# A change to a kernel

A Trainium2 kernel in Tile. Each change is traced through the code before it is run; then its result is given, and at the end why.

## The inputs

From the reference program:

~~~python
D_MODEL = 1024
BATCH = 1
SEQ = 512
DEPTH = 2
GRID_W = 64
CTX_LEN = 256
N_MIXERS = 2
N_ATTN_LAYERS = (DEPTH + 1) // 2
N_SSD_LAYERS = DEPTH // 2
EPS = 1e-6
HEAD_DIM = 64
N_HEADS = D_MODEL // HEAD_DIM
N_KV_HEADS = N_HEADS // 4
GQA_GROUP = N_HEADS // N_KV_HEADS
Q_DIM = N_HEADS * HEAD_DIM
KV_DIM = N_KV_HEADS * HEAD_DIM
QKV_DIM = Q_DIM + 2 * KV_DIM
Q_BLOCK = 128
ROPE_THETA = 10000.0
ROPE_AXIS_DIM = HEAD_DIM // 2
D_INNER = 2 * D_MODEL
SSM_HEAD_DIM = 64
N_SSM_HEADS = D_INNER // SSM_HEAD_DIM
N_SSM_GROUPS = 8
HEADS_PER_GROUP = N_SSM_HEADS // N_SSM_GROUPS
D_STATE = 128
D_CONV = 5
CHUNK = 128
GN = N_SSM_GROUPS * D_STATE
CONV_DIM = D_INNER + 2 * GN
SSD_IN_DIM = D_INNER + CONV_DIM + 2 * N_SSM_HEADS
D_FF = 2816
FFN_CONV = 3
kernel_name = "hybrid_gqa_ssd_prefix_dit_block"
~~~

The reference program's inputs, by name, type and shape:

~~~text
x: float32 [1, 512, 1024]
c: float32 [1, 1024]
ctx: float32 [1, 256, 1024]
c_ctx: float32 [1024]
ada_w: float32 [2, 1024, 6144]
ada_b: float32 [2, 6144]
norm_mix_w: float32 [2, 1024]
norm_ffn_w: float32 [2, 1024]
attn_w_qkv: float32 [1, 1024, 1536]
attn_q_norm: float32 [1, 64]
attn_k_norm: float32 [1, 64]
attn_w_o: float32 [1, 1024, 1024]
ssd_w_in: float32 [1, 1024, 6208]
ssd_conv_w: float32 [1, 5, 4096]
ssd_conv_b: float32 [1, 4096]
ssd_dt_bias_f: float32 [1, 8, 4]
ssd_dt_bias_b: float32 [1, 8, 4]
ssd_a_log_f: float32 [1, 8, 4]
ssd_a_log_b: float32 [1, 8, 4]
ssd_d: float32 [1, 8, 4]
ssd_norm_w: float32 [1, 2048]
ssd_w_out: float32 [1, 2048, 1024]
ffn_w_up: float32 [2, 1024, 5632]
ffn_conv_w: float32 [2, 3, 2816]
ffn_conv_b: float32 [2, 2816]
ffn_w_down: float32 [2, 2816, 1024]
~~~

## The kernel

This version passes the check below. Parts that the changes do not touch are left out, as marked.

~~~python
from contextlib import ExitStack
import numpy as np
import concourse.bass as bass
from concourse import mybir
P = 128
F32 = mybir.dt.float32
F32R = mybir.dt.float32r
AF = mybir.ActivationFunctionType
ALU = mybir.AluOpType
AX = mybir.AxisListType
PSUM = bass.MemoryType.PSUM
D = 1024
KT = D // P
L = 512
C = 256
T = L + C
HD = 64
NH = 16
NKV = 4
FF = 2816
NFT = FF // P
EPS = 1e-6
PC = {}
_n = 0
def _col(name, n):
    global _n
    PC[name] = _n
    _n += n
# ... lines 29 to 45 left out
NPAR = _n
CST_IDENT, CST_BLK, CST_SEL, CST_COS, CST_SIN = 0, 128, 130, 132, 132 + L
NCST = 132 + 2 * L
class Ctx:
    pass
def t3(g, name, dt=F32, n=T):
    return g.t3p.tile([P, n], dt, tag="t3", bufs=g.n3, name=name)
def t4(g, name, dt=F32):
    return g.p.tile([P, 1024], dt, tag="t4", bufs=10, name=name)
def _r(ap):
    return ap.bitcast(F32)
def split(g, src, hi, lo, lo_engine="dve", pin=False):
    nc = g.nc
    keep = g.tc.keep_in_program_order if pin else lambda i: i
    keep(nc.scalar.copy(hi, src))
    eng = nc.vector if lo_engine == "dve" else nc.gpsimd
    keep(eng.tensor_tensor(lo, src, _r(hi), ALU.subtract))
def load_w(g, dram, lo_engine="dve", pin=False):
    st = t4(g, "wst")
    wh = t4(g, "wh", F32R)
    wl = t4(g, "wl", F32R)
    g.nc.sync.dma_start(st, dram)
    split(g, st, wh, wl, lo_engine=lo_engine, pin=pin)
    return wh, wl
def mm3(g, w, outs, first, last):
    wh, wl = w
    mm = g.nc.tensor.matmul
    for out, (ah, al) in outs:
        mm(out, wh, ah, start=first, stop=False)
        mm(out, wh, al, start=False, stop=False)
    for out, (ah, al) in outs:
        mm(out, wl, ah, start=False, stop=last)
def ada(g, src, layer, chunks, m0, nm, big=True):
    nc = g.nc
    cols = nm * len(chunks) * P
    per = (1024 if big else T) // cols
    st = []
    for k0 in range(0, KT, per):
        n = min(per, KT - k0)
        t = t4(g, "wada") if big else t3(g, "wada")
        t = t[:, : n * cols]
        nc.sync.dma_start(t, src[:, k0 * cols : (k0 + n) * cols])
        st += [t[:, k * cols : (k + 1) * cols] for k in range(n)]
    yield 0
    ps = Bank(g, "ps_ada")
    n = cols // 4
    for k in range(KT):
        for j in range(4):
            nc.tensor.matmul(ps[32 * j : 32 * j + 32, 0:n], g.sc32[:, k, :], st[k][:, j * n : (j + 1) * n],
                             start=k == 0, stop=k == KT - 1)
    tr = g.t3p.tile([P, 512], F32, tag="t2", bufs=6, name="ada_tr")[:, 0:n]
    nc.vector.transpose(tr, ps[:, 0:n])
    yield BREAK
    tr = tr.rearrange("p (a m r) -> p a m r", a=len(chunks), r=32)
    for i, ch in enumerate(chunks):
        modulation(g, tr[:, i, :, 0:2], layer, ch, m0, nm)
    yield BREAK
def modulation(g, ps, layer, ch, m0, nm, nv=2):
    nc = g.nc
    c0 = PC[f"adab{layer}"] + ch * KT + m0
    md = g.mod[layer][ch][:, m0 : m0 + nm, :nv]
    nc.vector.tensor_tensor(md, ps, g.par[:, c0 : c0 + nm].unsqueeze(2).broadcast_to([P, nm, nv]), ALU.add)
    if ch in (1, 4):
        n0 = PC[("nmix" if ch == 1 else "nffn") + str(layer)] + m0
        nc.vector.scalar_tensor_tensor(g.moda[layer][ch][:, m0 : m0 + nm, :nv], md, 1.0,
                                       g.par[:, n0 : n0 + nm].unsqueeze(2).broadcast_to([P, nm, nv]),
                                       ALU.add, ALU.mult)
def ada_dve(g):
    nc = g.nc
    cb = g.t3p.tile([P, 2 * D], F32, name="cb")
    nc.sync.dma_start(cb, g.I["cflat"].broadcast_to([P, 2 * D]))
    follow(g, nc.scalar.activation(cb, cb, AF.Silu))
    for layer, ch, nv in [(0, 5, 2)] + [(1, ch, 2 if ch < 2 else 1) for ch in range(6)]:
        md = g.mod[layer][ch]
        for m in range(KT):
            w = g.t3p.tile([P, D], F32, tag="wada", bufs=3, name="wada")
            nc.sync.dma_start(w, g.I["adaT"][(ch + 1 if layer else 0) * KT + m])
            for v in range(nv):
                junk = g.t3p.tile([P, D], F32, tag="junk", bufs=1, name="junk")
# ... lines 125 to 128 left out
BREAK = object()
class Fill:
    def __init__(self):
        self.q, self.cool, self.left = [], {}, 0.0
    def add(self, gen):
        self.q.append(gen)
    def run(self, us):
        self.left = min(self.left, 0.0) + us
        self.cool = {g: n - 1 for g, n in self.cool.items() if n > 1}
        for g in list(self.q):
            while self.left > 0 and g not in self.cool:
                r = next(g, None)
                if r is None:
                    self.q.remove(g)
                    break
                if r is BREAK:
                    self.cool[g] = 3
                    self.left -= 1.0
                else:
                    self.left -= r
    def require(self, gen):
        for _ in gen:
            pass
        if gen in self.q:
            self.q.remove(gen)
    def drain(self):
        for g in self.q:
            for _ in g:
                pass
        self.q = []
def follow(g, bi):
    if g.last_act is not None:
        g.tc.add_manual_dep(bi.ins, g.last_act.ins.name, mybir.DependencyInfo(
            mybir.DependencyClass.NoSync, mybir.DependencyReason.DATA), reason="order of tables")
    g.last_act = bi
def ln_exp(g):
    follow(g, g.nc.scalar.preload_act_table_set("natural_log_exp_and_others"))
def rstd_rows(g, sq, n, cols, width, name, bank):
    nc = g.nc
    c = cols.shape[-1]
    nt = n // P
    ps = bank(f"ss{name}")
    for t in range(nt):
        nc.tensor.matmul(ps[:, t * c : (t + 1) * c], sq[:, t * P : (t + 1) * P], cols, start=True, stop=True)
    small = lambda nm: g.p.tile([P, nt * c], F32, tag="rst", bufs=8, name=nm)
    a, y, u = small("rsa"), small("rsy"), small("rsu")
    nc.vector.tensor_scalar(a, ps[:, : nt * c], 1.0 / width, EPS, ALU.mult, ALU.add)
    for f in ((lambda: nc.scalar.activation(y, a, AF.Ln)), (lambda: nc.scalar.activation(y, y, AF.Exp, scale=-0.5))):
        follow(g, f()) if g.tables else f()
    nc.vector.tensor_tensor(u, y, a, ALU.mult)
    nc.vector.scalar_tensor_tensor(u, y, -0.5, u, ALU.mult, ALU.mult)
    rb = t3(g, f"rb{name}", n=n)
    wide = lambda v: v.unsqueeze(2).broadcast_to([P, nt * c, P // c])
    nc.vector.scalar_tensor_tensor(rb.rearrange("p (a b) -> p a b", b=P // c), wide(u), 1.5, wide(y), ALU.add, ALU.mult)
    yield BREAK
    out = []
    for t0 in range(0, nt, 4):
        pt = bank(f"rsT{name}")
        for t in range(t0, min(nt, t0 + 4)):
            nc.tensor.transpose(pt[:, (t - t0) * P : (t - t0 + 1) * P], rb[:, t * P : (t + 1) * P], g.ident)
        yield (pt, t0 * P, min(n, (t0 + 4) * P))
def parts(x, a=0, b=1 << 30):
    x = x if isinstance(x, list) else [x]
    out, c = [], 0
    for ap in x:
        n = ap.shape[-1]
        lo, hi = max(a, c), min(b, c + n)
        if lo < hi:
            out.append((ap[:, lo - c : hi - c], lo - a, hi - a))
        c += n
    return out
def htiles(g, n, name):
    return tuple(g.p.tile([P, n], F32R, tag=f"h{n}", bufs=16, name=f"{p}{name}") for p in ("hh", "hl"))
def modulated(g, hl, x, rs, a, b, layer, ca, cb, v, m, pool=False):
    nc = g.nc
    n = b - a
    t = t3(g, "ht", n=n)
    for ap, c0, c1 in parts(x[m], a, b):
        nc.vector.scalar_tensor_tensor(t[:, c0:c1], ap, g.moda[layer][ca][:, m, v : v + 1], rs[:, c0:c1],
                                       ALU.mult, ALU.mult)
    bias = g.mod[layer][cb][:, m, v : v + 1]
    hi, lo = (h[:, a:b] for h in hl)
    if pool:
        nc.scalar.activation(t, t, AF.Identity, bias=bias)
        nc.scalar.copy(hi, t)
        nc.gpsimd.tensor_tensor(lo, t, _r(hi), ALU.subtract)
        return
    nc.scalar.activation(hi, t, AF.Identity, bias=bias)
    nc.vector.scalar_tensor_tensor(lo, t, bias, _r(hi), ALU.add, ALU.subtract)
SEGS = {1: [(1, 0, C)], 0: [(0, 0, L // 2), (0, L // 2, L)]}
def ending(streams):
    return [s for i in reversed(range(len(streams))) for s in SEGS[i]]
def S(g, name):
    return g.ps.tile([P, 1024], F32, tag="S", bufs=2, name=name)
def Bank(g, name):
    return g.ps.tile([P, 512], F32, tag="B", bufs=4, name=name)
class Norm:
    def __init__(self, g, layer, ca, cb, streams, name):
        self.g, self.a, self.name, self.streams = g, (layer, ca, cb), name, streams
        self.h = [[htiles(g, n, f"{name}{i}_{m}") for m in range(KT)] for i, (n, v) in enumerate(streams)]
        self.acc = {}
    def sq(self, seg, x, m):
        i, a, b = seg
        nc = self.g.nc
        sq = t3(self.g, f"sq{self.name}", n=b - a)
        for ap, c0, c1 in parts(x[i][m], a, b):
            nc.scalar.activation(sq[:, c0:c1], ap, AF.Square)
        if m in (0, 6):
            self.acc[seg, m] = sq
            return
        acc = self.acc[seg, 6 if m == 7 else 0]
        (nc.vector if m == 7 else nc.gpsimd).tensor_tensor(acc, acc, sq, ALU.add)
        if m == 7:
            nc.vector.tensor_tensor(acc, acc, self.acc[seg, 0], ALU.add)
    def gen(self, seg, x, lag=2):
        i, a, b = seg
        g, nc, n = self.g, self.g.nc, b - a
        for _ in range(lag):
            yield
        rows = rstd_rows(g, self.acc[seg, 6], n, g.ones[:, :1], D, self.name, lambda nm: Bank(g, nm))
        next(rows)
        for _ in range(lag):
            yield
        rs = t3(g, f"rs{self.name}", n=n)
        nc.scalar.copy(rs, next(rows)[0][:, :n])
        for m in range(KT):
            modulated(g, self.h[i][m], x[i], rs, a, b, *self.a, self.streams[i][1], m,
                      pool=m in ((1, 4) if a else (1, 3, 5, 7)))
            yield
def gemm_in(g, tiles, h, off, segs):
    for run in segs:
        for ps, w in tiles:
            for k in range(KT):
                ks = slice(k * P, (k + 1) * P)
                mm3(g, (w[0][:, ks], w[1][:, ks]),
                    [(ps[:, off[i] + a : off[i] + b], tuple(t[:, a:b] for t in h[i][k])) for i, a, b in run],
                    k == 0, k == KT - 1)
                yield
def firsts(g, *units):
    return [load_w(g, u) for u in units]
def first_tiles(g, ws, norm, bg):
    ends = ending(norm.streams)
    tiles = [(S(g, "ps_first"), w) for w in ws]
    for _ in gemm_in(g, tiles, norm.h, (0, L), [[s] for s in ends]):
        next(bg, None)
    for _ in bg:
        pass
    return [ps for ps, _ in tiles]
def attention(g, fill, X, late):
    nc, I = g.nc, g.I
    S64 = slice(0, 64), slice(64, 128)
    Bk, Sb = (lambda name: Bank(g, name)), (lambda name: S(g, name))
    t2 = lambda name, dt=F32: g.t3p.tile([P, 512], dt, tag="t2", bufs=6, name=name)
    g.h = [[htiles(g, n, f"a{i}_{m}") for m in range(KT)] for i, n in enumerate((L, C))]
    hl, hc = g.h
    kn = g.par[:, PC["kn"] : PC["kn"] + 1]
    ET = mybir.EngineType
# ... lines 286 to 289 left out
    slabs = []
    spare = [("pr", 3, 1024)] * 3 + [("acc", 1, 1024)] + [("mrow", 2, T)] * 2 + [("o", 2, T)] * 2
    def slab_tile(name):
        if not spare:
            return t3(g, name, F32R)
        tag, bufs, n = spare.pop(0)
        return g.t3p.tile([P, n], F32R, tag=tag, bufs=bufs, name=name)[:, :W6]
    def slab():
        k = len(slabs)
        slabs.append(None)
        st = t4(g, "wst")[:, :W6]
        nc.sync.dma_start(st, I["wslab"][k])
        yield
        slabs[k] = hi, lo = slab_tile("wsh"), slab_tile("wsl")
        split(g, st, hi, lo, lo_engine="pool" if k < 7 else "dve")
    loads = [slab() for _ in range(KT)]
    xs = [[X[:, m, c0:c1] for m in range(KT)] for c0, c1 in ((0, L), (L, T))]
    next(mods[0])
    next(loads[0])
    nc.sync.dma_start(g.cst, I["cst"][:, :CST_COS])
    for m in range(1, 5):
        next(mods[m])
        next(loads[m])
        if m == 2:
            for a in range(0, KT, 4):
                nc.sync.dma_start(X[:, a : a + 4, L:], I["ctxT"][a * P : (a + 4) * P].rearrange("(k p) t -> p k t", p=P))
    warm = Bk("warm")
    def warmth(n):
        for _ in range(n):
            nc.tensor.matmul(warm[:, :P], g.ones, g.ones, start=True, stop=True)
    warmth(38)
    acc = t3(g, "acc", n=L)
    for m in range(KT):
        sq = t2("sql") if m else acc
# ... lines 324 to 327 left out
    g.qn8 = g.const.tile([P, 1], F32, name="qn8")
    nc.vector.tensor_scalar(g.qn8, g.par[:, PC["qn"] : PC["qn"] + 1], HD ** -0.5, None, ALU.mult)
    e = g.p.tile([P, 2 * KT], F32, name="silu")
    nc.scalar.activation(e, g.cin, AF.Exp, scale=-1.0)
# ... lines 332 to 338 left out
    rsl, _, _ = next(norm)
# ... lines 340 to 346 left out
    def k_step(m, j, out, h):
        ks = slice(j * P, (j + 1) * P)
        mm3(g, tuple(w[:, ks] for w in slabs[m]), [(out, h[m])], m == 0, m == KT - 1)
    for m in range(KT):
# ... lines 351 to 368 left out
        for j in range(6):
            if m + 1 < KT and j == 0:
                next(mods[m + 1])
            k_step(m, j, pl[j], hl)
            if m + 1 < KT:
                if j == 0:
                    next(loads[m + 1], None)
                if j == 0 + 1:
                    next(mods[m + 1])
                    modulated(g, hl[m + 1], xs[0], rsl, 0, L, 0, 1, 0, 0, m + 1)
            if m >= 4 and j == 1:
                for a in (2 * m - 8, 2 * m - 7):
                    modulated(g, hc[a], xs[1], rsc, 0, C, 0, 1, 0, 1, a, pool=True)
    for _ in mods:
        next(_, None)
    man.__exit__(None, None, None)
    nc.sync.dma_start(g.cs, I["cst"][:, CST_COS:])
    raw = [t3(g, f"raw{j}") for j in range(6)]
    for j in range(6):
        nc.scalar.copy(raw[j][:, :L], pl[j])
    wv = []
    vt = [g.t3p.tile([P, NKV * HD], F32, name=f"v{t}") for t in range(T // P)]
    def values():
        for t in range(T // P):
            h, c0 = (hl, t * P) if t < 4 else (hc, t * P - L)
            ps = Bk("ps_v")
            for k in range(KT):
                w = tuple(w[:, (k % 4) * 256 : (k % 4 + 1) * 256] for w in wv[k // 4])
                ah, al = (a[:, c0 : c0 + P] for a in h[k])
                for i, (s, mv) in enumerate(((ah, w[0]), (ah, w[1]), (al, w[0]))):
                    nc.tensor.matmul(ps[:, :256], s, mv, start=k == 0 and i == 0, stop=k == KT - 1 and i == 2)
                yield 0.32
            nc.scalar.copy(vt[t], ps[:, :256])
    def normed(qs, gain, eng):
        sq = t3(g, "qsq")
        nc.scalar.activation(sq, qs, AF.Square)
        nc.scalar.activation(qs, qs, AF.Identity, scale=gain)
        sw = t2("qsw")
        for b in range(4):
            nc.sync.dma_start(sw[32 * (b ^ 1) : 32 * (b ^ 1) + 32], qs[32 * b : 32 * b + 32, :L])
        eng.tensor_tensor(qs[:, :L], qs[:, :L], g.cos, ALU.mult)
        eng.tensor_tensor(sw, sw, g.sin, ALU.mult)
        eng.tensor_tensor(qs[:, :L], qs[:, :L], sw, ALU.add)
        for r in rstd_rows(g, sq, T, g.blk, HD, "q", Bk):
            if r is not BREAK:
                pt, c0, c1 = r
                nc.vector.tensor_tensor(qs[:, c0:c1], qs[:, c0:c1], pt[:, : c1 - c0], ALU.mult)
            yield BREAK
    k2 = {}
    def keys(j, qs, eng):
        yield from normed(qs, kn, eng)
        nat = t3(g, f"kh{j}", F32R), t3(g, f"kl{j}", F32R)
        swp = t3(g, f"khs{j}", F32R), t3(g, f"kls{j}", F32R)
        split(g, qs, *nat)
        for a, b in zip(swp, nat):
            for e in range(2):
                nc.sync.dma_start(_r(a)[S64[e]], _r(b)[S64[1 - e]])
        k2[2 * j], k2[2 * j + 1] = (nat, swp), (swp, nat)
        yield 0
    qprep = {}
    qraw = {p: raw[j] for p, j in ((0, 1), (1, 2), (2, 4), (3, 5))}
    def qproj(p):
        st = t4(g, "wst")
        nc.sync.dma_start(st, I["wq"][p - 4])
        yield
        w = t4(g, "wh", F32R), t4(g, "wl", F32R)
        split(g, st, *w, lo_engine="pool")
        yield
        qs = qraw[p] = t3(g, "qs")
        for h, c0, n in ((hc, L, C), (hl, 0, L)):
            ps = Bk("ps_q")
            for k in range(KT):
                ks = slice(k * P, (k + 1) * P)
                mm3(g, (w[0][:, ks], w[1][:, ks]), [(ps[:, :n], h[k])], k == 0, k == KT - 1)
                yield 3 * n / 2400
            nc.scalar.copy(qs[:, c0 : c0 + n], ps[:, :n])
    def queries(p, eng):
        qs = qraw[p]
        yield from normed(qs, g.qn8, eng)
        qprep[p] = t3(g, "qh", F32R), t3(g, "ql", F32R)
        split(g, qs, *qprep[p])
        yield 0
    onesr = g.const.tile([P, P], F32R, name="onesr")
    nc.scalar.copy(onesr, g.ones)
    id2 = g.const.tile([P, HD], F32, name="id2")
    for h in S64:
        nc.gpsimd.tensor_copy(id2[h], g.ident[h, h])
    small = lambda name, dt=F32: g.p.tile([P, 2, T // P], dt, tag="mx", bufs=4, name=name)
    class Pair:
        def __init__(self, p):
            self.p, self.kv = p, p // 2
            self.todo = []
        def maxima(self):
            qh, kh = qprep[self.p][0], [h for h, _ in k2[self.kv]]
            lat, ctx, mz = small("ma"), small("mb"), small("mz")
            def scores(ts, k0, n, out):
                ps = Sb("ps_m")
                for i, t in enumerate(ts):
                    for e in range(2):
                        nc.tensor.matmul(ps[:, 512 * e + n * i : 512 * e + n * i + n], qh[S64[e], t * P : (t + 1) * P],
                                         kh[e][S64[e], k0 : k0 + n], start=True, stop=True)
                nc.vector.reduce_max(out[:, :, ts[0] : ts[-1] + 1], ps.rearrange("p (e t k) -> p e t k", e=2, k=n),
                                     axis=AX.X, negate=True)
            scores((4, 5), L, C, lat)
            nc.vector.tensor_copy(ctx[:, :, 4:], lat[:, :, 4:])
            yield
            for t in (0, 2):
                scores((t,), 0, L, lat)
                yield
                scores((t + 1,), 0, L, lat)
                yield
                scores((t, t + 1), L, C, ctx)
                if t:
                    for e in range(2):
                        for h in range(2):
                            nc.vector.tensor_tensor(mz.rearrange("p h t -> p t h")[S64[e], :, h], lat[S64[h], e],
                                                    ctx[S64[h], e], ALU.min)
                    self.diag = g.t3p.tile([P, T], F32R, tag="mrow", bufs=2, name=f"diag{self.p}")
                    v = self.diag.rearrange("p (t h q) -> p t h q", h=2, q=64)
                    for h in range(2):
                        nc.vector.tensor_tensor(v[:, :, h], id2.unsqueeze(1).broadcast_to([P, T // P, 64]),
                                                mz[:, h].unsqueeze(2).broadcast_to([P, T // P, 64]), ALU.mult)
                yield
        def steps(self):
            (qh, ql), kk = qprep[self.p], k2[self.kv]
            po = acc = None
            o = g.t3p.tile([P, T], F32, tag="o", bufs=2, name=f"o{self.p}")
            def values(po, pr, t, off, n, first, last):
                v = vt[t][:, self.kv * HD : (self.kv + 1) * HD]
                for e in range(2):
                    nc.tensor.matmul(po[S64[e], :n], v, pr[:, 512 * e + off : 512 * e + off + n], start=first, stop=last)
            def final(po, ps, acc, out):
                n = out.shape[-1]
                for e in range(2):
                    nc.tensor.matmul(ps[S64[e], :n], g.ones[:, :HD], acc[:, n * e : n * e + n], start=True, stop=True)
                y, u = t2("y")[:, :n], t2("u")[:, :n]
                nc.scalar.activation(y, ps, AF.Ln)
                nc.scalar.activation(y, y, AF.Exp, scale=-1.0)
                nc.vector.tensor_tensor(out, po, y, ALU.mult)
                nc.vector.scalar_tensor_tensor(u, ps, -1.0, y, ALU.mult, ALU.mult)
                nc.vector.scalar_tensor_tensor(out, u, 2.0, out, ALU.add, ALU.mult)
            def later_lat(po, pr, t, acc):
                values(po, pr, t, 0, L, t == 0, t == 5)
                if t == 5:
                    final(po, Bk("ps_sum"), acc, o[:, :L])
            def later_ctx(pr, acc):
                pc = Bk("ps_oc")
                for t in range(2):
                    values(pc, pr, 4 + t, C * t, C, t == 0, t == 1)
                final(pc[:, :C], pc[:, C:], acc, o[:, L:])
                if self.p < 6:
                    nc.sync.dma_start(odram[self.p], o)
            prev = None
            for t in range(7):
                ps, pr = Sb("ps_s"), g.t3p.tile([P, 1024], F32, tag="pr", bufs=3, name="pr")
                for q0, n, k0, off in (((0, L, t * P, 0),) if t < 6 else ((L, C, L, 0), (L, C, L + P, C))):
                    q, k = slice(q0, q0 + n), slice(k0, k0 + P)
                    outs = [ps[:, 512 * e + off : 512 * e + off + n] for e in range(2)]
                    for i, (a, b) in enumerate(((0, qh), (1, qh), (0, ql))):
                        for e in range(2):
                            nc.tensor.matmul(outs[e], kk[e][a][S64[e], k], b[S64[e], q], start=i == 0, stop=False)
                    for e in range(2):
                        nc.tensor.matmul(outs[e], onesr[S64[e]], self.diag[S64[e], q], start=False, stop=True)
                nc.scalar.activation(pr, ps, AF.Exp)
                if t == 0:
                    po = Bk("ps_o")
                elif t == 1:
                    acc = g.t3p.tile([P, 1024], F32, tag="acc", bufs=1, name="acc")
                    nc.vector.tensor_tensor(acc, prev, pr, ALU.add)
                elif t < 6:
                    nc.vector.tensor_tensor(acc, acc, pr, ALU.add)
                else:
                    acc = t2("accc")
                    halves = pr.rearrange("p (e k q) -> p e k q", e=2, k=2)
                    nc.vector.tensor_tensor(acc.rearrange("p (e q) -> p e q", e=2), halves[:, :, 0], halves[:, :, 1], ALU.add)
                prev = pr
                yield (lambda t=t, pr=pr, po=po, acc=acc: later_lat(po, pr, t, acc)) if t < 6 else (
                    lambda pr=pr, acc=acc: later_ctx(pr, acc))
            g.o.append(o)
    early = [keys(0, raw[0], nc.vector), queries(0, nc.vector)]
    for n, j in enumerate((0, 1, 2, 4, 5, 3)):
        ps = Bk("ps_c")
        for k in range(KT):
            k_step(k, j, ps[:, :C], hc)
        nc.scalar.copy(raw[j][:, L:], ps[:, :C])
        if n in (1, 3):
            wv.append(load_w(g, I["wv"][len(wv)], pin=True))
        for i in {1: "k", 2: "q", 3: "kk", 4: "qqk", 5: "q"}.get(n, ""):
            next(early[i == "q"])
    vals = values()
    for gen in early:
        for _ in gen:
            next(vals)
            next(vals)
    qgen = {p: queries(p, nc.gpsimd) for p in range(1, 8)}
    kgen = keys(1, raw[3], nc.gpsimd)
    g.oT = []
    odram = [g.dp.tile([P, T], F32, name=f"odram{p}") for p in range(6)]
    def osplit(p):
        hl_, hc_ = htiles(g, L, f"ol{p}"), htiles(g, C, f"oc{p}")
        o = g.o[p]
        if p < 6:
            o = t3(g, f"od{p}")
            nc.sync.dma_start(o, odram[p])
        split(g, o[:, :L], *hl_)
        split(g, o[:, L:T], *hc_)
        g.oT.append((hl_, hc_))
    adas, fill.q = list(fill.q), []
    items = [adas.pop(0) if o == "a" else qproj(int(o)) for o in "a4a567aaaa"]
    tails = []
    def stream():
        for it in items[:2]:
            next(it)
        yield
        for i, it in enumerate(items):
            if i + 2 < len(items):
                next(items[i + 2])
            if i + 1 < len(items) and i + 1 in (1, 3, 4, 5):
                next(items[i + 1])
            if i in (1, 3, 4, 5):
                yield from it
            else:
                next(it)
                tails.append([2, it])
                yield 1.95
    def spread(us):
        nonlocal owed
        for e in list(tails):
            e[0] -= 1
            if e[0] == 0:
                for _ in e[1]:
                    pass
                tails.remove(e)
        owed += us
        while owed > 0:
            r = next(side, None)
            if r is None:
                return
            owed -= r
    owed, side = 0.0, stream()
    prep = {0: qgen[3], 1: kgen, 2: qgen[4], 3: qgen[5], 4: qgen[6], 5: qgen[7]}
    g.o = []
    pairs = [Pair(p) for p in range(NH // 2)]
    m = pairs[0].maxima()
    for i, _ in enumerate(vals):
        if i % 5 == 2:
            next(m, None)
        if i % 6 == 5:
            next(qgen[1], None)
        if i in (12, 26, 30, 34):
            next(qgen[2], None)
        if i == 20:
            next(side)
    for gen in (m, qgen[1], qgen[2]):
        for _ in gen:
            pass
    late_step = None
    for p in range(NH // 2):
        m = iter(())
        if p < 7:
            m = pairs[p + 1].maxima()
        if p == 6:
            for _ in side:
                pass
            for _, gen in tails:
                for _ in gen:
                    pass
        for t, todo in enumerate(pairs[p].steps()):
            next(m, None)
            if late_step:
                late_step()
            late_step = todo
            if t == 0:
                if p == 6:
                    for i in range(5):
                        osplit(i)
                    late()
            if p == 7 and t == 3:
                osplit(5)
                osplit(6)
            if p < 6:
                if t in (0, 3, 4, 5):
                    next(prep[p])
                if t == 6:
                    for _ in prep[p]:
                        pass
                spread(1.04)
            else:
                fill.run(2.9)
    late_step()
    osplit(7)
def down(g, ws, acts, gate, streams, x, order, norm=None, ms=range(KT), side=iter(())):
    nc = g.nc
    bg = iter(())
    for group in order:
        for m in ms:
            cols = slice(m * P, (m + 1) * P)
            ps = [(i, a, b, Bank(g, f"ps_d{i}")[:, : b - a]) for i, a, b in group]
            for i, a, b, o in ps:
                for k, (wh, wl) in enumerate(ws):
                    mm3(g, (wh[:, cols], wl[:, cols]), [(o, tuple(t[:, a:b] for t in acts[k][i]))],
                        k == 0, k == len(ws) - 1)
            for i, a, b, o in ps:
                for ap, c0, c1 in parts(x[i][m], a, b):
                    v = streams[i][1]
                    nc.vector.scalar_tensor_tensor(ap, o[:, c0:c1], gate[:, m, v : v + 1], ap, ALU.mult, ALU.add)
                if norm:
                    norm.sq((i, a, b), x, m)
            next(bg, None)
            next(side, None)
        if norm:
            for _ in bg:
                pass
            bg = norm.gen(group[0], x, 2)
    return bg
def ffn(g, layer, streams, x, h, first, nxt=None, side=iter(()), after=()):
    nc, I = g.nc, g.I
    ns = len(streams)
    tot = sum(n for n, _ in streams)
    off = [0, L]
# ... lines 689 to 691 left out
    def gemm(t):
        if t % NFT == 0:
            ps = first[t // NFT]
        else:
            w = load_w(g, I["wup"][layer, t])
            if t % NFT == 1:
                out = []
                for i in range(ns):
                    ps = Bank(g, "ps_up1")
                    for _ in gemm_in(g, [(ps, w)], h, (0, 0), [[s] for s in whole[0] if s[0] == i]):
                        pass
                    out.append((ps, [i]))
                return [(ps[:, : streams[i][0]], off[i], off[i] + streams[i][0], i) for ps, (i,) in out]
            ps = S(g, "ps_up")
            for _ in gemm_in(g, [(ps, w)], h, off, [[s] for s in whole[0]]):
                pass
        return [(ps[:, :tot], 0, tot, None)]
    def up(f):
        pg = gemm(f)
        cv = t3(g, "cv", n=tot)
        w0, w1, w2 = (c[:, f : f + 1] for c in cw)
        for ps, a, b, _ in pg:
# ... lines 714 to 721 left out
        for _ in range(some):
            next(side, None)
        pu = gemm(NFT + f)
        for _ in range(some):
            next(side, None)
        hd = t3(g, "hd", n=tot)
        for ps, a, b, _ in pu:
            nc.vector.tensor_tensor(hd[:, a:b], cv[:, a:b], ps, ALU.mult)
        hi, lo = t3(g, "hdh", F32R, n=tot), t3(g, "hdl", F32R, n=tot)
# ... lines 731 to 737 left out
    acts, pend, wf = {}, None, []
    def flush(fs, order, norm=None, after=None):
        ws = [load_w(g, I["wdown"][layer, f * P : (f + 1) * P]) for f in fs]
        if after:
            wf.extend(firsts(g, *after))
        return down(g, ws, [acts.pop(f) for f in fs], gate, streams, x, order, norm, side=side)
    for fs in segs:
# ... lines 745 to 749 left out
    for _ in side:
# ... lines 751 to 754 left out
def ssd(g, x, norm, wf, bg, close):
    nc, I, tc = g.nc, g.I, g.tc
# ... lines 757 to 760 left out
    pool = lambda n, **k: ph.enter_context(tc.tile_pool(name=n, bufs=1, **k))
    dp = pool("dram", space=bass.MemoryType.DRAM)
    xd = dp.tile([D, L], F32, name="xd")
# ... lines 764 to 767 left out
    TW = L + 2 + C
    t3 = lambda g, nm, dt=F32: g.t3p.tile([P, TW], dt, tag="t3", bufs=g.n3, name=nm)
    t2 = lambda nm, dt=F32, n=512: g.t3p.tile([P, n], dt, tag="t2", bufs=39, name=nm)
    small = lambda nm, shape: g.t3p.tile(shape, F32, name=nm)
    tok = lambda t: slice(t * P + (2 if t >= 4 else 0), (t + 1) * P + (2 if t >= 4 else 0))
    def gemm(w, streams):
        ps = S(g, "ps_in")
        for _ in gemm_in(g, [(ps, w)], h, (0, L), [[(i, 0, (L, C)[i])] for i in streams]):
            pass
        return ps
    H2 = 64
    ps = ps_dt
# ... lines 780 to 782 left out
    TH = T // 2
# ... lines 784 to 786 left out
        hs, src = slice(i * H2, (i + 1) * H2), ps[i * H2 : (i + 1) * H2, i * TH : (i + 1) * TH]
        nc.scalar.activation(e[hs], src, AF.Abs, bias=par("dtb", 0)[hs])
        nc.scalar.activation(dt[hs], src, AF.Relu, bias=par("dtb", 0)[hs])
    follow(g, nc.scalar.activation(e, e, AF.Exp, scale=-1.0))
# ... lines 791 to 809 left out
    ad, ead = dp.tile([H2, L], F32, name="ad"), dp.tile([H2, L], F32, name="ead")
    for dst, src in ((ad, acs), (ead, la)):
# ... lines 812 to 818 left out
    late = []
    def conv(ps, j, both, cv):
# ... lines 821 to 827 left out
        for tap in (0, 1, 3, 4):
            i = nc.vector.scalar_tensor_tensor(cv, raw[:, tap : tap + n], par(f"sw{tap}", j), cv, ALU.mult, ALU.add)
            while late:
                g.tc.add_manual_dep(i.ins, late.pop().ins.name, mybir.DependencyInfo(
# ... lines 832 to 836 left out
    def inproj(gi):
        G = Group()
# ... lines 839 to 844 left out
        for name, i, st in (("B", 2, (1, 0)), ("C", 3, (0,))):
# ... lines 846 to 858 left out
    acc = [None]
    def core(gi, G):
        xt = g.t3p.tile([P, nt, 256], F32, tag="xt", bufs=1, name="xt")
        for t0, t1 in ((0, 2), (2, 4), (4, nt)):
# ... lines 863 to 870 left out
        for t0, t1 in ((0, 4), (4, nt)):
# ... lines 872 to 874 left out
            nc.scalar.copy(Bt[:, t0 * P : t1 * P], pt[:, : (t1 - t0) * P])
        def weighted(d, t0, t1):
            w = t3(g, "xw")[:, : (t1 - t0) * 256].rearrange("p (t r q) -> p t r q", r=4, q=HD)
            h0 = d * 32 + 4 * gi
            nc.vector.tensor_tensor(w, xt[:, t0:t1].rearrange("p t (r q) -> p t r q", q=HD),
                                    dw[:, t0:t1, h0 : h0 + 4].unsqueeze(3).broadcast_to([P, t1 - t0, 4, HD]), ALU.mult)
            return {t: w[:, t - t0].rearrange("p r q -> p (r q)") for t in range(t0, t1)}
        st = []
# ... lines 883 to 909 left out
        W = []
        for r in range(4):
            hd = 4 * gi + r
            E = []
# ... lines 914 to 935 left out
        for pr in range(2):
# ... lines 937 to 1016 left out
    xn = [[g.p.tile([P, C], F32, tag="h256", bufs=16, name=f"x{m}{i}") for i in range(2)] for m in range(KT)]
# ... lines 1018 to 1021 left out
    def ysplit():
        j = len(ys)
        w = par("snw", j)
        hi, lo = htiles(g, L, f"y{j}") if j < 8 else (t2("yh", F32R), t2("yl", F32R))
        nc.scalar.activation(hi, gated[j], AF.Identity, scale=w)
        nc.vector.scalar_tensor_tensor(lo, gated[j], w, _r(hi), ALU.mult, ALU.subtract)
        ys.append((hi, lo))
    gate = g.mod[1][2]
    rs = t2("rsy")
    def add_out(m, ps, a, b):
        t = t2("wot")
        nc.vector.scalar_tensor_tensor(t[:, a:b], ps, gate[:, m, 0:1], rs[:, a:b], ALU.mult, ALU.mult)
        for ap, c0, c1 in parts(xn[m], a, b):
            nc.vector.tensor_tensor(ap, ap, t[:, a + c0 : a + c1], ALU.add)
    po = [S(g, "ps_wo") for _ in range(2)]
    pm = [po[i // 2][:, (i % 2) * 512 : (i % 2) * 512 + L] for i in range(4)]
    def m_tile(m, ws, ps, a, b, ks, bg=iter(())):
        for k in ks:
            c0 = (k % 8) * P
            mm3(g, tuple(w[:, c0 : c0 + P] for w in ws[k // 8]), [(ps, tuple(t[:, a:b] for t in ys[k]))],
                k == 0, k == 15)
            if k % 2:
                next(bg, None)
# ... lines 1045 to 1065 left out
    for m in range(4):
        for seg in SEGS[0]:
            nxt.sq(seg, [xn], m)
    for m in (4, 5):
        if m > 4:
            ws, ps = wm(m), Bank(g, "ps_wo")
            m_tile(m, ws, ps, 0, L, range(16))
        add_out(m, ps, 0, L)
        for seg in SEGS[0]:
            nxt.sq(seg, [xn], m)
    wt = [wm(m) for m in (6, 7)]
    wf = firsts(g, I["wup"][1, 0], I["wup"][1, NFT])
    bg = iter(())
    for seg in SEGS[0]:
        _, a, b = seg
        for m in (6, 7):
            ps = Bank(g, "ps_wo")[:, : b - a]
            m_tile(m, wt[m - 6], ps, a, b, range(16), bg)
            add_out(m, ps, a, b)
            nxt.sq(seg, [xn], m)
        for _ in bg:
            pass
        bg = nxt.gen(seg, [xn], 2 if a == 0 else 4)
    first = first_tiles(g, wf, nxt, bg)
    ph.close()
    return [xn], nxt, first
def body(nc, tc, I, out, dbg=None):
    g = Ctx()
    g.nc, g.tc, g.I = nc, tc, I
    g.last_act, g.tables = None, False
    es = ExitStack()
    pool = lambda n, st=es, **k: st.enter_context(tc.tile_pool(name=n, bufs=1, **k))
    g.const, g.p = pool("const"), pool("p")
    g.ps = g.t3p = None
    phx, pha = ExitStack(), ExitStack()
    X = pool("x", phx).tile([P, KT, T], F32, name="X")
    g.t3p, g.n3 = pool("pa", pha), 18
    g.dp = pool("adram", pha, space=bass.MemoryType.DRAM)
    g.ps = pool("ps", space=PSUM)
    cst = g.cst = g.const.tile([P, CST_COS], F32, name="cst")
    g.cs = g.t3p.tile([P, 2 * L], F32, name="cs")
    g.cos, g.sin = g.cs[:, :L], g.cs[:, L:]
    g.par = g.const.tile([P, NPAR], F32, name="par")
    for m in range(0, KT, 2):
        nc.sync.dma_start(X[:, m : m + 2, :L], I["xT"][m * P : (m + 2) * P].rearrange("(k p) t -> p k t", p=P))
    nc.sync.dma_start(g.par, I["par"])
    g.ident, g.blk, g.sel = (cst[:, a:b] for a, b in
                             ((CST_IDENT, CST_IDENT + P), (CST_BLK, CST_BLK + 2), (CST_SEL, CST_SEL + 2)))
    g.ones = g.const.tile([P, P], F32, name="ones")
    nc.vector.memset(g.ones, 1.0)
    g.sc32 = g.const.tile([P, KT, 32], F32, name="sc32")
    nc.vector.memset(g.sc32, 0.0)
    tc.keep_in_program_order(nc.scalar.preload_act_table_set("natural_log_exp_and_others"))
    g.cin = g.par[:, PC["cc"] : PC["cc"] + 2 * KT]
    g.mod = [[g.const.tile([P, KT, 2], F32, name=f"mod{i}{c}") for c in range(6)] for i in range(2)]
    g.moda = [{c: g.const.tile([P, KT, 2], F32, name=f"moda{i}{c}") for c in (1, 4)} for i in range(2)]
    fill = Fill()
    for i in range(6):
        fill.add(ada(g, I["adaB"][i], 0, (2 + i // 2,), 4 * (i % 2), 4))
    streams = [(L, 0), (C, 1)]
    x = [[X[:, m, a:b] for m in range(KT)] for a, b in ((0, L), (L, T))]
    def project(fs):
        ws = [load_w(g, I["w_o"][f * P : (f + 1) * P]) for f in fs]
        yield 0
        for i in range(2):
            for m in range(KT):
                down(g, ws, [g.oT[f] for f in fs], g.mod[0][2], streams, x, [[(i, 0, streams[i][0])]], ms=[m])
                yield 3 * len(fs) * streams[i][0] / 2400
    def late():
        for fs in ((0, 1, 2), (3, 4), (5, 6, 7))[:-1]:
            fill.add(project(fs))
    attention(g, fill, X, late)
    fill.drain()
    g.tables = True
    nrm = Norm(g, 0, 4, 3, streams, "f0")
    ws = [load_w(g, I["w_o"][f * P : (f + 1) * P]) for f in ((0, 1, 2), (3, 4), (5, 6, 7))[-1]]
    wf = firsts(g, I["wup"][0, 0], I["wup"][0, NFT])
    bg = down(g, ws, [g.oT[f] for f in ((0, 1, 2), (3, 4), (5, 6, 7))[-1]], g.mod[0][2], streams, x, [[s] for s in ending(streams)], nrm)
    first = first_tiles(g, wf, nrm, bg)
    pha.close()
    phf = ExitStack()
    g.t3p, g.n3 = pool("pf", phf), 24
    def dump():
        for m in range(KT):
            for i in range(2):
                nc.sync.dma_start(out[m * P : (m + 1) * P, i * L : i * L + streams[i][0]], x[i][m])
        return phf.close(), phx.close(), es.close()
    if dbg and dbg.get("stage") == 1:
        return dump()
    nxt = Norm(g, 1, 1, 0, streams, "s")
    bg, wf = ffn(g, 0, streams, x, nrm.h, first, nxt, ada_dve(g), (I["wdt"], I["win"][0]))
    if dbg and dbg.get("stage") == 2:
        return dump()
    def close():
        phf.close()
        phx.close()
    x, nrm, first = ssd(g, x, nxt, wf, bg, close)
    phf = ExitStack()
    g.t3p, g.n3 = pool("pg", phf), 24
    if not (dbg and dbg.get("stage") == 3):
        ffn(g, 1, [(L, 0)], x, nrm.h, first)
    for m in range(KT):
        for ap, c0, c1 in parts(x[0][m]):
            nc.sync.dma_start(out[m * P : (m + 1) * P, c0:c1], ap)
    phf.close()
    es.close()
def host(inputs):
    f = {k: np.asarray(v) for k, v in inputs.items()}
    ct = np.ascontiguousarray
    def tilesM(w):
        return ct(w.reshape(KT, P, -1, P).transpose(2, 1, 0, 3)).reshape(-1, P, KT * P)
    par = np.zeros((P, NPAR), np.float32)
    def put(name, v):
        v = np.ascontiguousarray(v).reshape(-1, P).T
        par[:, PC[name] : PC[name] + v.shape[1]] = v
# ... lines 1181 to 1192 left out
    for nm, key in (("alog", "ssd_a_log"), ("dtb", "ssd_dt_bias")):
        par[:, PC[nm]] = np.tile(np.concatenate([f[key + "_f"][0].reshape(-1), f[key + "_b"][0].reshape(-1)]), 2)
# ... lines 1195 to 1201 left out
    par[:, PC["qn"]] = np.tile(f["attn_q_norm"][0][perm], 2)
    par[:, PC["kn"]] = np.tile(f["attn_k_norm"][0][perm], 2)
# ... lines 1204 to 1219 left out
    cst[:, CST_COS : CST_COS + L] = np.tile(cos, (4, 1))
# ... lines 1221 to 1239 left out
def kernel(**inputs):
# ... lines 1241 to 1245 left out
    aps = {
        k[3:]: nc.dram_tensor(k, a.shape, mybir.dt.from_np(a.dtype), kind="ExternalInput").ap()
        for k, a in arrays.items()
    }
    out = nc.dram_tensor("out_dram", (D, L), F32, kind="ExternalOutput").ap()
# ... lines 1251 to 1255 left out
~~~

## The check

Each version is built for the chip and then run in the instruction-level simulator with its race detector on. The run must end, and the outputs must be finite and agree with the reference within bounds. A version can fail by a data race, a semaphore race, a deadlock, NaN or inf, wrong values, a read of memory that it has not written, or a refusal by the build. The simulator fills memory that was never written with NaN and refuses most reads of bytes that still belong to an earlier tile. Tile gives a tile its slot at its first write; tiles of one tag take their slots in the order in which the code first writes them, while other ready work may be reordered; a deadlock over slots is found when the kernel is built.

## Change 1, to the kernel above

~~~diff
--- before.py
+++ after.py
@@ -57,9 +57,10 @@
 def split(g, src, hi, lo, lo_engine="dve", pin=False):
     nc = g.nc
     keep = g.tc.keep_in_program_order if pin else lambda i: i
-    keep(nc.scalar.copy(hi, src))
+    cast = keep(nc.scalar.copy(hi, src))
     eng = nc.vector if lo_engine == "dve" else nc.gpsimd
     keep(eng.tensor_tensor(lo, src, _r(hi), ALU.subtract))
+    return cast
 def load_w(g, dram, lo_engine="dve", pin=False):
     st = t4(g, "wst")
     wh = t4(g, "wh", F32R)
@@ -161,6 +162,9 @@
         g.tc.add_manual_dep(bi.ins, g.last_act.ins.name, mybir.DependencyInfo(
             mybir.DependencyClass.NoSync, mybir.DependencyReason.DATA), reason="order of tables")
     g.last_act = bi
+def behind(g, bi, other):
+    g.tc.add_manual_dep(bi.ins, other.ins.name, mybir.DependencyInfo(
+        mybir.DependencyClass.NoSync, mybir.DependencyReason.DATA), reason="kept behind")
 def ln_exp(g):
     follow(g, g.nc.scalar.preload_act_table_set("natural_log_exp_and_others"))
 def rstd_rows(g, sq, n, cols, width, name, bank):
@@ -177,15 +181,20 @@
         follow(g, f()) if g.tables else f()
     nc.vector.tensor_tensor(u, y, a, ALU.mult)
     nc.vector.scalar_tensor_tensor(u, y, -0.5, u, ALU.mult, ALU.mult)
-    rb = t3(g, f"rb{name}", n=n)
-    wide = lambda v: v.unsqueeze(2).broadcast_to([P, nt * c, P // c])
-    nc.vector.scalar_tensor_tensor(rb.rearrange("p (a b) -> p a b", b=P // c), wide(u), 1.5, wide(y), ALU.add, ALU.mult)
+    if c == 1:
+        nc.vector.scalar_tensor_tensor(a, u, 1.5, y, ALU.add, ALU.mult)
+        root = lambda t: a[:, t : t + 1].broadcast_to([P, P])
+    else:
+        rb = t3(g, f"rb{name}", n=n)
+        wide = lambda v: v.unsqueeze(2).broadcast_to([P, nt * c, P // c])
+        nc.vector.scalar_tensor_tensor(rb.rearrange("p (a b) -> p a b", b=P // c), wide(u), 1.5, wide(y),
+                                       ALU.add, ALU.mult)
+        root = lambda t: rb[:, t * P : (t + 1) * P]
     yield BREAK
-    out = []
     for t0 in range(0, nt, 4):
         pt = bank(f"rsT{name}")
         for t in range(t0, min(nt, t0 + 4)):
-            nc.tensor.transpose(pt[:, (t - t0) * P : (t - t0 + 1) * P], rb[:, t * P : (t + 1) * P], g.ident)
+            nc.tensor.transpose(pt[:, (t - t0) * P : (t - t0 + 1) * P], root(t), g.ident)
         yield (pt, t0 * P, min(n, (t0 + 4) * P))
 def parts(x, a=0, b=1 << 30):
     x = x if isinstance(x, list) else [x]
@@ -237,9 +246,9 @@
             self.acc[seg, m] = sq
             return
         acc = self.acc[seg, 6 if m == 7 else 0]
-        (nc.vector if m == 7 else nc.gpsimd).tensor_tensor(acc, acc, sq, ALU.add)
         if m == 7:
             nc.vector.tensor_tensor(acc, acc, self.acc[seg, 0], ALU.add)
+        (nc.vector if m == 7 else nc.gpsimd).tensor_tensor(acc, acc, sq, ALU.add)
     def gen(self, seg, x, lag=2):
         i, a, b = seg
         g, nc, n = self.g, self.g.nc, b - a
@@ -249,8 +258,7 @@
         next(rows)
         for _ in range(lag):
             yield
-        rs = t3(g, f"rs{self.name}", n=n)
-        nc.scalar.copy(rs, next(rows)[0][:, :n])
+        rs = next(rows)[0][:, :n]
         for m in range(KT):
             modulated(g, self.h[i][m], x[i], rs, a, b, *self.a, self.streams[i][1], m,
                       pool=m in ((1, 4) if a else (1, 3, 5, 7)))
@@ -427,12 +435,15 @@
         yield 0
     qprep = {}
     qraw = {p: raw[j] for p, j in ((0, 1), (1, 2), (2, 4), (3, 5))}
+    exps = []
     def qproj(p):
         st = t4(g, "wst")
         nc.sync.dma_start(st, I["wq"][p - 4])
         yield
         w = t4(g, "wh", F32R), t4(g, "wl", F32R)
-        split(g, st, *w, lo_engine="pool")
+        cast = split(g, st, *w, lo_engine="pool")
+        if exps:
+            behind(g, cast, exps[-1])
         yield
         qs = qraw[p] = t3(g, "qs")
         for h, c0, n in ((hc, L, C), (hl, 0, L)):
@@ -529,7 +540,7 @@
                             nc.tensor.matmul(outs[e], kk[e][a][S64[e], k], b[S64[e], q], start=i == 0, stop=False)
                     for e in range(2):
                         nc.tensor.matmul(outs[e], onesr[S64[e]], self.diag[S64[e], q], start=False, stop=True)
-                nc.scalar.activation(pr, ps, AF.Exp)
+                exps.append(nc.scalar.activation(pr, ps, AF.Exp))
                 if t == 0:
                     po = Bk("ps_o")
                 elif t == 1:
@@ -564,12 +575,13 @@
     kgen = keys(1, raw[3], nc.gpsimd)
     g.oT = []
     odram = [g.dp.tile([P, T], F32, name=f"odram{p}") for p in range(6)]
+    od, wos = {}, []
+    def ofetch(p):
+        od[p] = t3(g, f"od{p}")
+        nc.sync.dma_start(od[p], odram[p])
     def osplit(p):
         hl_, hc_ = htiles(g, L, f"ol{p}"), htiles(g, C, f"oc{p}")
-        o = g.o[p]
-        if p < 6:
-            o = t3(g, f"od{p}")
-            nc.sync.dma_start(o, odram[p])
+        o = od.pop(p) if p < 6 else g.o[p]
         split(g, o[:, :L], *hl_)
         split(g, o[:, L:T], *hc_)
         g.oT.append((hl_, hc_))
@@ -583,7 +595,7 @@
         for i, it in enumerate(items):
             if i + 2 < len(items):
                 next(items[i + 2])
-            if i + 1 < len(items) and i + 1 in (1, 3, 4, 5):
+            if i + 1 in (3, 4, 5):
                 next(items[i + 1])
             if i in (1, 3, 4, 5):
                 yield from it
@@ -617,8 +629,10 @@
             next(qgen[1], None)
         if i in (12, 26, 30, 34):
             next(qgen[2], None)
-        if i == 20:
+        if i == 16:
             next(side)
+        if i == 30:
+            next(items[1])
     for gen in (m, qgen[1], qgen[2]):
         for _ in gen:
             pass
@@ -627,34 +641,45 @@
         m = iter(())
         if p < 7:
             m = pairs[p + 1].maxima()
-        if p == 6:
-            for _ in side:
-                pass
-            for _, gen in tails:
-                for _ in gen:
-                    pass
         for t, todo in enumerate(pairs[p].steps()):
             next(m, None)
             if late_step:
                 late_step()
             late_step = todo
-            if t == 0:
-                if p == 6:
-                    for i in range(5):
-                        osplit(i)
-                    late()
-            if p == 7 and t == 3:
-                osplit(5)
-                osplit(6)
             if p < 6:
                 if t in (0, 3, 4, 5):
                     next(prep[p])
                 if t == 6:
                     for _ in prep[p]:
                         pass
-                spread(1.04)
+                    if p == 5:
+                        ofetch(0)
+                spread(0.94)
+                continue
+            if p == 6 and t < 5:
+                if t < 4:
+                    ofetch(t + 1)
+                osplit(t)
+                wos.append(load_w(g, I["w_o"][t * P : (t + 1) * P]))
+            if p == 6 and t == 2:
+                late(wos[:3], (0, 1, 2))
+            if p == 6 and t == 4:
+                late(wos[3:], (3, 4))
+            if p == 7 and t == 2:
+                ofetch(5)
+            if p == 7 and t == 3:
+                osplit(5)
+                osplit(6)
+            if p == 6 and t < 3:
+                spread(1.3)
+                if t == 2:
+                    for _ in side:
+                        pass
+                    for _, gen in tails:
+                        for _ in gen:
+                            pass
             else:
-                fill.run(2.9)
+                fill.run(3.5)
     late_step()
     osplit(7)
 def down(g, ws, acts, gate, streams, x, order, norm=None, ms=range(KT), side=iter(())):
@@ -1124,16 +1149,13 @@
         fill.add(ada(g, I["adaB"][i], 0, (2 + i // 2,), 4 * (i % 2), 4))
     streams = [(L, 0), (C, 1)]
     x = [[X[:, m, a:b] for m in range(KT)] for a, b in ((0, L), (L, T))]
-    def project(fs):
-        ws = [load_w(g, I["w_o"][f * P : (f + 1) * P]) for f in fs]
-        yield 0
+    def project(fs, ws):
         for i in range(2):
             for m in range(KT):
                 down(g, ws, [g.oT[f] for f in fs], g.mod[0][2], streams, x, [[(i, 0, streams[i][0])]], ms=[m])
                 yield 3 * len(fs) * streams[i][0] / 2400
-    def late():
-        for fs in ((0, 1, 2), (3, 4), (5, 6, 7))[:-1]:
-            fill.add(project(fs))
+    def late(ws, fs):
+        fill.add(project(fs, ws))
     attention(g, fill, X, late)
     fill.drain()
     g.tables = True
~~~

### Trace

1. The diff, in order.
 - `split` returns `cast`; `behind` adds a NoSync edge.
 - `rstd_rows`, c == 1: the root goes into `a` (tag rst, 8 slots) and is transposed through a stride-0 view; no `rb` tile.
 - `Norm.sq`: the two adds at m == 7 swap places.
 - `Norm.gen`: `rs` stays in a PSUM bank (tag B, 4 slots).
 - `qproj`: its cast goes behind the latest Exp; `exps` collects the Exps.
 - `ofetch` is separated from `osplit` (tag t3, DRAM `odram`).
 - `stream()` steps `items[1]` no longer; the values loop steps it at i == 30 and starts `side` at i == 16 (tag t4, 10 slots).
 - Pair loop: `spread(1.04)` becomes `spread(0.94)`. Draining `side`, the w_o loads, `osplit` and `late` move within p = 6; the fill budget is 3.5.
 - `project` and `late` receive loaded weights.

2. `rstd_rows`. With y ≈ a^-1/2, `u` becomes -0.5·y²·a, and `(u + 1.5) * y` is the same Newton step, now written into `a`, whose old value was last read by `u = y * a`. For tile t, in[p, j] = a[p, t], so the transpose gives out[j, p] = a[p, t]: every row holds the token roots, as with `rb`. The operand keeps partitions in dim 0 and has only a zero element step later, which fits the operand form the Trainium skill's SBUF page describes. For c == 2 the old path remains. The values hold.

3. `Norm.sq`. At m == 7, `acc` is `self.acc[seg, 6]`. The sum is sq6 + acc0 + sq7 in either order, acc0 having been traced through m = 5. Only rounding changes.

4. `rs` in PSUM. Its only reader is the first instruction of `modulated`, `nc.vector.scalar_tensor_tensor(t[:, c0:c1], ap, ..., rs[:, c0:c1], ...)`. There `ap` is an SBUF slice, so one tensor input is in PSUM, which the Trainium skill's PSUM page allows. The gpsimd branch reads `t` and `hi`, both SBUF.
 Can the held bank starve `down`? Each m takes one B bank for one segment, so three slots still rotate. At the end of `ssd`, the second segment needs `ps_wo` for m = 6 and 7 beside `rs`: three of four. The modulated writes there wait for h512 slots freed by those matmuls, and the matmuls need no further bank. No cycle appears.

5. `behind`. Are any edges forward? `exps[-1]` was traced before the cast, both run on ScalarE, and at i == 30 `exps` is empty. All edges point back in program order.

6. Tag t4 around i == 30. Live: wv 4, the first ada's `wada` 4 (cols = 512, per = 2, 8/2 = 4), qproj(4)'s `wst` 1. `wh` makes 10 and `wl` 11. The eleventh waits for a `wv` tile, whose last matmuls are traced by i = 47. Those matmuls need no t4 write, and other ready work may be reordered past the waiting subtract. Later, in `stream` at i = 6, three ada groups of 4 exceed 10 in trace order likewise, with release by matmuls that depend on none of the waiting loads. No deadlock here.

7. Pace of `side` against its consumers. `prep = {..., 2: qgen[4], 3: qgen[5], 4: qgen[6], 5: qgen[7]}` starts `queries(p + 2)` at t = 0 of pair p, before that step's `spread`. `queries` runs `normed`, whose first instruction is `nc.scalar.activation(sq, qs, AF.Square)` over all T = 768 columns. The question is whether `qproj` has by then traced both `nc.scalar.copy(qs[:, c0 : c0 + n], ps[:, :n])` lines.
 Costs: an ada item yields 1.95. A qproj yields 8 × 0.32 for the context and then 8 × 0.64 for the latents, 7.68 in all. The bare `yield` of `stream` is used up at i == 16, and the setup yields of each qproj are taken by separate `next` calls, so `spread` sees only these numbers. Cumulative order a, 4, a, 5, 6, 7, a…:
 - q4's last yield at 1.95 + 7.68 = 9.63
 - second ada at 11.58
 - q5's last yield at 19.26
 - q6's last yield at 26.94
 - q7's last yield at 34.62
 The latent copy comes after the last yield, so `side` has to be resumed once more after that total.

8. Trips by hand, 7 spreads per pair, `while owed > 0`.
 - p = 2, t = 0: 14 × 0.94 = 13.16 > 9.63; q4 is complete.
 - p = 3, t = 0: 21 × 0.94 = 19.74. Spread 20 (18.80) ends at 19.26; spread 21 has owed > 0 and resumes, which traces q5's copy. Complete, with 0.48 to spare.
 - p = 4, t = 0: 28 × 0.94 = 26.32. The boundary before q6's last yield is 26.94 - 0.64 = 26.30, below 26.32, so one more `next` reaches 26.94 and the loop stops. The generator is suspended at its last yield, and the copy into `qs[:, 0:512]` has not been traced.
 - p = 5, t = 0: 35 × 0.94 = 32.90 < 34.62. q7 began at 26.94, passed its context copy after 29.50, and is in the middle of its latent matmuls. Its copy into `qs[:, 0:512]` is not traced either.
 With 1.04 the same points are 29.12 > 26.94 and 36.40 > 34.62, so the old pace completed both.

9. Does anything else finish qproj(6) first? `for _ in prep[p]` drains only the query generator. `side` is drained at p = 6, t = 2. `tails` holds ada items alone. The values loop advances only qproj(4). `qraw[6]` exists, because `qs = qraw[p] = t3(g, "qs")` ran, so there is no Python error. Its columns 512 to 767 have a writer; columns 0 to 511 have none before the Square and the in-place Identity scale. Since dependencies follow the traced accesses, the later copy becomes a write after those reads and cannot be moved ahead of them. The bytes read are unwritten bytes of a reused t3 slot.

10. The remaining places. `ofetch(0)` to `ofetch(4)` are each traced before the matching `osplit`, and `odram[0]` to `odram[4]` are stored by the late steps of pairs 0 to 4 earlier. `odram[5]` is stored by pair 5's last late step, run at p = 6, t = 0, before `ofetch(5)` at p = 7, t = 2. `late` is called at t = 2 and t = 4, after `osplit` has appended outputs 0–2 and 3–4. Draining `side` at p = 6, t = 2 precedes the fill runs that use the ada results. Nothing earlier than step 8 fails.

11. Forecast. The slot waits of step 6 are plausible but close. The shortened pace is certain on every schedule: pair 4 makes `queries(6)` read the first 512 columns of its `qs` tile before any instruction writes them, and pair 5 repeats it for `qs` of 7. The first failure expected is a read of memory that was not written or still holds another tile's data.

Verdict before the run: it reads memory that it has not written, or goes out of bounds (chance of passing: 3 in 100).

### Result

The version read memory that it had not written, or went out of bounds.

~~~text
RuntimeError: Attempt to read data for sbuf tensor qs_2342 (id: 322) accessed memory that's potentially conflicting with
  - qs_1616 (line 52, 
~~~

## Trying a fix

Steps 7 and 8 found it: at `spread(0.94)` queries 6 and 7 read latent columns of `qs` before the copy. `qs_2342` fits such a tile, `qs_1616` an earlier one; the cut message names no pair. Completion needs 28·x > 26.94 and 35·x > 34.62, so x > 0.9892.

~~~diff
--- before.py
+++ after.py
@@ -655,5 +655,5 @@
                     if p == 5:
                         ofetch(0)
-                spread(0.94)
+                spread(1.0)
                 continue
             if p == 6 and t < 5:
~~~

At 1.0 the totals are 14, 21, 28 and 35 against 9.63, 19.26, 26.94 and 34.62, so each projection is resumed past its last yield before its query starts; the least margin is 0.38. By the end of pair 5 the total of 42 brings the last ada's matmuls into the trace, ahead of the w_o loads. The remaining risk is a later fault hidden so far: ten t4 slots held by `wos`, or a PSUM bank held by `rs`. Chance of passing: 82 in 100.

The patched version passed the check.

The run confirms that pace 1.0 passes the check; the patched version was not run on a chip. The patch cures the fault: both latent copies are traced before their reads. It gives up part of the slower pace: with 42 spent by the end of pair 5, only ada tails remain for pair 6. The 0.38 margin is hand-tuned; `qs = qraw[p] = t3(g, "qs")`, which publishes an unfilled tile, remains. If `qraw[p]` were set only after the copies, too slow a pace would end in a KeyError in `queries` while the kernel is traced.

## Why change 1 failed

Tile orders by traced accesses, so a read traced before the write of its bytes is not held back for that write. What stopped the run is the stated check, which refuses unwritten bytes and bytes of an earlier tile. In the kernel before, `spread(1.04)` protected these lines: 29.12 exceeds 26.94, and 36.40 exceeds 34.62.

A chip would be harmed: by the code, the norm factors of the latent queries of pairs 6 and 7 come from stale columns, and the late copy then overwrites the scaled and rotated columns with the raw projection (not run).

The trace in hindsight. The forecast was right, by the true cause. Step 8 decided it: recounted, 26.32 lies between 26.30 and 26.94, so the generator stops at its last yield; 32.90 falls short of 34.62. Step 7's totals also hold.

Step 1 is false in "`stream()` steps `items[1]` no longer": `for it in items[:2]` still steps it once and `yield from it` finishes it; only its second setup step moved to i == 30.

Step 4's h512 claim rests partly on left-out lines, and step 6's reordering is a guess about the scheduler. The run got past the build, so step 6's slot doubt did not end in a deadlock.

To carry over. When a change alters the pace at which a background generator is stepped, add up its yields to the last write and compare with the budget spent before each fixed point where a consumer reads; remember that code after the last yield needs one more resume.
